# A change to a kernel

A Trainium2 kernel in raw Bass. Each change is traced through the code before it is run; then its result is given, and at the end why.

## The inputs

From the reference program:

~~~python
D_MODEL = 1024
BATCH = 1
SEQ = 128
DEPTH = 2
DEC_BATCH = 1
DEC_SEQ = 512
PAST_LEN = 256
GRID_W = 64
GLA_HEADS = 4
GLA_DV = D_MODEL // 8
GLA_DK = GLA_DV // 2
GLA_RANK = 16
GLA_TAU = 16.0
GLA_CHUNK = 32
GMLP_CHUNK = 128
GMLP_CH = 128
GMLP_GROUPS = (D_MODEL // 2) // GMLP_CH
ATTN_HEADS = 8
ATTN_KV_HEADS = 2
ATTN_HEAD_DIM = 64
ATTN_GROUP = ATTN_HEADS // ATTN_KV_HEADS
WINDOW = 128
ATTN_BLOCK = 128
ROPE_BASE = 10000.0
BRANCH_W = D_MODEL // 2
N_BRANCH = 3
N_GROUPS = 4
EXPERTS_PER_GROUP = 4
N_EXPERTS = N_GROUPS * EXPERTS_PER_GROUP
TOP_K_IN_GROUP = 2
EXPERT_FF = D_MODEL // 4
LN_EPS = 1e-5
IN_WIDTHS = (GLA_HEADS * GLA_DK, GLA_HEADS * GLA_DK, GLA_HEADS * GLA_DV, GLA_HEADS * GLA_DV,
             GLA_RANK, GLA_RANK, 2 * GMLP_GROUPS * GMLP_CH,
             ATTN_HEADS * ATTN_HEAD_DIM, ATTN_KV_HEADS * ATTN_HEAD_DIM, ATTN_KV_HEADS * ATTN_HEAD_DIM,
             N_BRANCH * D_MODEL)
IN_COLS = sum(IN_WIDTHS)
F32 = jnp.float32
~~~

The reference program's inputs, by name, type and shape:

~~~text
x_prompt: float32 [1, 128, 1024]
x_sample: float32 [1, 512, 1024]
state_gla: float32 [1, 2, 2, 4, 64, 128]
cache_k: float32 [1, 2, 256, 2, 64]
cache_v: float32 [1, 2, 256, 2, 64]
c: float32 [1, 1024]
c_ctx: float32 [1024]
ada_w: float32 [2, 1024, 6144]
ada_b: float32 [2, 6144]
w_in: float32 [2, 1024, 6432]
gla_gate_w: float32 [2, 2, 16, 256]
gla_gate_b: float32 [2, 2, 256]
gla_norm_g: float32 [2, 512]
gmlp_ln_g: float32 [2, 512]
gmlp_ln_b: float32 [2, 512]
gmlp_ws: float32 [2, 4, 128, 128]
gmlp_bs: float32 [2, 4, 128]
attn_sink: float32 [2, 8]
w_branch: float32 [2, 3, 512, 1024]
w_out: float32 [2, 1024, 1024]
ln1_g: float32 [2, 1024]
ln1_b: float32 [2, 1024]
ln2_g: float32 [2, 1024]
ln2_b: float32 [2, 1024]
router_group_w: float32 [2, 1024, 4]
router_group_b: float32 [2, 4]
router_expert_w: float32 [2, 1024, 16]
router_expert_b: float32 [2, 16]
expert_w_gate: float32 [2, 16, 1024, 256]
expert_w_up: float32 [2, 16, 1024, 256]
expert_w_down: float32 [2, 16, 256, 1024]
~~~

## The kernel

This version passes the check below. Parts that the changes do not touch are left out, as marked.

~~~python
from contextlib import ExitStack
import numpy as np
import concourse.bass as bass
from concourse import mybir
F32, I32, BF16 = mybir.dt.float32, mybir.dt.int32, mybir.dt.bfloat16
ALU, ACT, AXL = mybir.AluOpType, mybir.ActivationFunctionType, mybir.AxisListType
P = 128
D = 1024
KD = D // P
DEPTH = 2
T = 5
TOK = T * P
# ... lines 13 to 20 left out
ALPHA = (2.0 * DEPTH) ** 0.25
# ... lines 22 to 45 left out
def build_tables():
# ... lines 47 to 153 left out
    for n, (key, eng) in enumerate(jobs):
        count[eng] += 1
        number[key] = n
        moved[key] = (eng, count[eng])
    assert len(blocks) % RING == 0
    return jobs, number, moved, blocks, moe_block
# ... lines 160 to 165 stand in the diff
                      ("tile", TILES)):
    CONST[_name] = (_at, _width)
    _at += _width
CONST_W = _at
def const_tile():
# ... lines 171 to 175 left out
    put("ident", r == q)
# ... lines 177 to 206 left out
def build_program(nc, A):
    with ExitStack() as ctx:
        def sb(name, width, dt=F32, parts=P):
            return ctx.enter_context(nc.sbuf_tensor(name, [parts, width], dt))
        per_layer = []
        def sem(name):
            per_layer.append(ctx.enter_context(nc.semaphore(name)))
            return per_layer[-1]
# ... lines 215 to 220 left out
        ar = sb("ar", 11904)
# ... lines 222 to 225 left out
        w2 = sb("w2", 512)
# ... lines 227 to 232 left out
        st = sb("st", 64)
# ... lines 234 to 238 left out
        ident = cst("ident")
# ... lines 240 to 243 left out
        x3 = xr[:, :].rearrange("p (t d) -> p t d", t=T)
# ... lines 245 to 251 left out
        aqk = ar[:, 0:2560].rearrange("p (c t) -> p c t", c=4)
        t1 = ar[:, 0:2560].rearrange("p (c t v) -> p c t v", c=4, t=T)
        pbuf = [ar[:, 641 * i:641 * (i + 1)] for i in range(4)]
        pTbuf = [ar[:, 2564 + 640 * i:3204 + 640 * i] for i in range(4)]
        bufA, bufM, bufB = (ar[:, 2560 + 640 * i:3200 + 640 * i] for i in range(3))
        gsb = [ar[:, 2560 + 512 * i:3072 + 512 * i] for i in range(2)]
        tmp5 = ar[:, 3584:4224]
        ktok = [ar[:, 4480 + 640 * i:5120 + 640 * i] for i in range(2)]
        kvt = ar[:, 5760:7040].rearrange("p (t c) -> p t c", t=T)
        kT = ar[:, 7040:8320].rearrange("p (g t) -> p g t", g=KV_HEADS)
        kcT = ar[:, 8320:8832].rearrange("p (g t) -> p g t", g=KV_HEADS)
        ckn = ar[:, 8832:9088].rearrange("p (a c) -> p a c", a=2)
        cvn = ar[:, 9088:9344].rearrange("p (a c) -> p a c", a=2)
        lr = ar[:, 9344:9984]
        sq = [ar[:, 9984 + 640 * i:10624 + 640 * i] for i in range(2)]
        wsn = ar[:, 9984:10496].rearrange("p (g s) -> p g s", g=4)
        spare = ar[:, 11264:11392]
        s0 = ar[:, 11392:11904].rearrange("p (c v) -> p c v", c=4)
        sig = sq
        gtmp = lr
# ... lines 272 to 277 stand in the diff
        for name, width in (("lg", T * LOGITS), ("ge", 20), ("G", 20), ("gx", 20), ("gm", 5), ("gs", 5), ("gp", 5),
                            ("es", 20), ("e2", 20), ("E1", 20), ("E2", 20), ("m1", 5), ("m2", 5), ("dq", 5),
                            ("w1", 5), ("w2", 5), ("big", 80), ("M1", 80), ("M2", 80), ("M", 80), ("rk", 96),
                            ("cmp", 80), ("nt", 16), ("end", 16), ("base", 16), ("pos", 10), ("ex", TILES + 1),
                            ("exc", TILES * NE), ("pairs", TILES // 2)):
            R[name] = ar[:, at:at + width]
# ... lines 284 to 291 left out
        yg = [[(hT, br)[w][:, D * t:D * (t + 1)] for w in range(2)] for t in range(T)]
        ysum = [mg[:, D * (2 + i):D * (3 + i)] for i in range(2)]
# ... lines 294 to 298 left out
        PS = ctx.enter_context(nc.psum_tensor("PS", [P, 4, 1024], F32))
# ... lines 300 to 303 left out
        start_in, const_in, x_in_sem, x_copied, w2_zero, zeroed = (
            ctx.enter_context(nc.semaphore(n)) for n in ("start_in", "const_in", "x_in", "x_copied", "w2_zero", "zeroed"))
        filled, act_moved, dve_moved = sem("filled"), sem("act_moved"), sem("dve_moved")
        landed = [sem(f"landed{i}") for i in range(RING)]
        vectors_in, gates_in, mixer_in, router_in = (sem(n) for n in ("vectors_in", "gates_in", "mixer_in", "router_in"))
        act_step, dve_step = sem("act_step"), sem("dve_step")
        acc_ready = sem("acc_ready")
        abs_done, softplus, decay_ready, exp_ready, qk_ready = (
            sem(n) for n in ("abs_done", "softplus", "decay_ready", "exp_ready", "qk_ready"))
        var_ready, std_ready, vn_ready = sem("var_ready"), sem("std_ready"), sem("vn_ready")
        rope_ready, states_in, square_ready, bra_ready = (
            sem(n) for n in ("rope_ready", "states_in", "square_ready", "bra_ready"))
        exp_done, p_ready = sem("exp_done"), sem("p_ready")
        merged, brb_ready, x_back, ln_rows = sem("merged"), sem("brb_ready"), sem("x_back"), sem("ln_rows")
        x1_done, h2_ready, masks_ready, route_ready, scattered = (
            sem(n) for n in ("x1_done", "h2_ready", "masks_ready", "route_ready", "scattered"))
        gexp_in, gexp = sem("gexp_in"), sem("gexp")
        silu_ready = sem("silu_ready")
        xg_in = [sem(f"xg_in{i}") for i in range(2)]
        y_stored = [sem(f"y_stored{i}") for i in range(2)]
        yg_in = [[sem(f"yg_in{t}{w}") for w in range(2)] for t in range(T)]
        experts_done = sem("experts_done")
# ... lines 326 to 333 stand in the diff
        MOVED_SEM = {"A": act_moved, "D": dve_moved}
        def slot(key):
            return PS[:, NUMBER[key] % 4, :]
        def wait_filled(eng, key, more=0):
# ... lines 338 to 370 left out
        def row_sums(step, block, sums):
            w = block.rearrange("p (k c) -> p k c", k=KD)
            for k in range(KD):
                for c in range(2):
# ... lines 375 to 377 left out
                    else:
                        last = nc.vector.scalar_tensor_tensor(out=out, in0=w[:, k, :], scalar=scalar, in1=out, op0=ALU.mult, op1=ALU.add)
# ... lines 380 to 388 left out
        def first_mod(b, ps):
            return nc.vector.tensor_tensor(mod3[:, 2 * b:2 * b + 2, :], ps[:, 0:4].rearrange("p (f c) -> p f c", c=2),
                                           vec[:, V_NEXT + 2 * b:V_NEXT + 2 * b + 2].unsqueeze(2).to_broadcast([P, 2, 2]), ALU.add)
        with nc.Block() as block:
# ... lines 393 to 402 left out
            def _(sp):
                for b in range(MOD_FIRST):
                    if b >= RING:
                        sp.wait_ge(start_filled, b - RING + 2)
                    if b == 1:
                        sp.wait_ge(start_in, 16 * 4)
                    sp.dma_start(ring[:, b % RING * BLK:(b % RING + 1) * BLK].rearrange("p (k c) -> p k c", k=KD),
                                 A["ada_w"][0, :, 256 * b:256 * (b + 1)].rearrange("(k p) c -> p k c", p=P)).then_inc(start_landed[b % RING], 16)
            @block.gpsimd
            def _(pool):
                pool.memset(w2[:, :], 0.0).then_inc(w2_zero, 1)
                pool.wait_ge(start_landed[3], 16)
                pool.dma_start(x3, x_in.rearrange("(t p) d -> p t d", p=P)).then_inc(x_in_sem, 16)
# ... lines 416 to 439 left out
            def _(dve):
                def bias_added(b):
                    dve.wait_ge(start_filled, b + 2)
                    first_mod(b, PS[:, (b + 1) % 4, :]).then_inc(start_moved, 1)
                dve.wait_ge(start_filled, 1)
                nc.vector.tensor_copy(vec[:, 0:V_ADA], PS[:, 0, 0:V_ADA]).then_inc(start_moved, 1)
# ... lines 446 to 455 left out
                nc.vector.tensor_scalar(mod[:, 16:32], mod[:, 16:32], 1.0, None, ALU.add).then_inc(start_moved, 1)
        with nc.Fori(0, DEPTH) as l:
            with nc.Block() as block:
# ... lines 459 to 473 left out
                def _(sp):
                    for n, (name, _) in enumerate(BLOCKS[:MOE_BLOCK]):
                        if n >= RING:
                            wait_filled(sp, BLOCKS[n - RING][1])
                        src = block_source(l, name)
                        k, c = src.shape[1], src.shape[2]
                        sp.dma_start(ring_slot(name)[:, 0:k * c].rearrange("p (k c) -> p k c", k=k), src)\
                            .then_inc(landed[n % RING], 16)
                    sp.wait_ge(route_ready, 1)
                    def strip_load(e, s):
                        strip = ring[:, 3 * s * BLK:(3 * s + 2) * BLK].rearrange("p (k c) -> p k c", k=KD)
                        sp.dma_start(strip[:, :, 0:FF], A["expert_w_gate"][l, e, :, :].rearrange("(k p) f -> p k f", p=P))\
                            .then_inc(landed[3 * s], 16)
                        sp.dma_start(strip[:, :, FF:2 * FF], A["expert_w_up"][l, e, :, :].rearrange("(k p) f -> p k f", p=P))\
                            .then_inc(landed[3 * s + 1], 16)
                    def down_load(e, s):
                        sp.dma_start(ring[:, (3 * s + 2) * BLK:(3 * s + 3) * BLK].rearrange("p (k c) -> p k c", k=2),
                                     A["expert_w_down"][l, e, :, :].rearrange("(k p) d -> p k d", p=P))\
                            .then_inc(landed[3 * s + 2], 16)
                    def rows_load(tile, s):
                        sp.dma_start(xg[s], rows[bass.ds(P * tile, P), :]).then_inc(xg_in[s], 16)
                    for s in range(2):
                        e = sp.value_load(exi[0:1, s:s + 1], min_val=0, max_val=NE - 1)
                        strip_load(e, s)
                        if s == 0:
                            sp.wait_ge(scattered, 16 * 2 * T)
                        rows_load(s, s)
                        down_load(e, s)
                    wait_filled(sp, ("xg", 0))
                    rows_load(2, 0)
                    pairs = sp.value_load(exi[0:1, TILES:TILES + 1], min_val=1, max_val=TILES // 2)
                    with sp.Fori(1, TILES // 2) as i:
                        with sp.If(i < pairs):
                            more = 2 * PER_TILE * (i - 1)
                            for s in range(2):
                                e = sp.value_load(exi[0:1, bass.ds(2 * i + s, 1)], min_val=0, max_val=NE - 1)
                                wait_filled(sp, ("gu", s), more)
                                strip_load(e, s)
                                wait_filled(sp, ("xg", s + 1), more)
                                rows_load(2 * i + s + 1, (s + 1) % 2)
# ... lines 514 to 520 stand in the diff
                    yield vst[V_ADA:V_NORM, :], A["ada_b"][l, :].rearrange("(r c) -> r c", c=P)
                    yield vst[V_NORM:V_GB, :], A["gla_norm_g"][l, :].rearrange("(r c) -> r c", c=P)
                    yield vst[V_GB:V_ROWS, :], A["gla_gate_b"][l, :, :].rearrange("d (r c) -> (d r) c", c=P)
                    yield vst[V_NEXT:V_ADA, :], A["ada_b"][next_layer, 0:2 * D].rearrange("(r c) -> r c", c=P)
# ... lines 525 to 541 left out
                def _(pool):
                    pool.wait_ge(w2_zero, 1)
                    for h in range(2):
                        for d in range(2):
                            pool.dma_start(w2[64 * h + RANK * d:64 * h + RANK * (d + 1), 256 * d:256 * (d + 1)], A["gla_gate_w"][l, d, :, :])\
# ... lines 547 to 558 left out
                    pool.dma_start(A["new_k"][l, :, :], kvt[:, 0, 0:P]).then_inc(kv_out, 16)
                    pool.dma_start(A["new_v"][l, :, :], kvt[:, 0, P:2 * P]).then_inc(kv_out, 16)
                    for c in range(4):
                        wait_moved(pool, ("kv", c))
                        pool.dma_start(A["new_state"][l, c // 2, 2 * (c % 2):2 * (c % 2) + 2, :, :].rearrange("h k v -> (h k) v"),
                                       t1[:, c, 0, :]).then_inc(kv_out, 16)
                    pool.wait_ge(kv_out, 16 * 6)
# ... lines 566 to 570 left out
                    for v, (vector, cond) in enumerate(((0, 1), (0, 0), (2, 1), (2, 0), (1, 1), (1, 0))):
                        pool.dma_start(bcA[:, v, :] if v < 2 else bcB[:, v - 2, :], mod_rows[vector, cond, :].partition_broadcast(P))\
# ... lines 573 to 575 left out
                    pool.dma_start(x3, y_out.rearrange("(t p) d -> p t d", p=P)).then_inc(x_back, 16)
                    pool.dma_start(bcA[:, 2, :], A["ln1_g"][l, :].partition_broadcast(P)).then_inc(ln_rows, 16)
                    pool.dma_start(bcA[:, 3, :], A["ln1_b"][l, :].partition_broadcast(P)).then_inc(ln_rows, 16)
                    pool.wait_ge(x1_done, T)
                    pool.wait_ge(ln_rows, 16 * 2)
                    pool.dma_start(bcA[:, 2, :], A["ln2_g"][l, :].partition_broadcast(P)).then_inc(ln_rows, 16)
                    pool.dma_start(bcA[:, 3, :], A["ln2_b"][l, :].partition_broadcast(P)).then_inc(ln_rows, 16)
                    pool.wait_ge(zeroed, 16)
                    for cond in range(2):
                        pool.dma_start(bcA[:, 1 - cond, :], mod_rows[3, cond, :].partition_broadcast(P)).then_inc(mod_rows_in, 16)
# ... lines 586 to 591 left out
                    pool.wait_ge(experts_done, 1)
                    pool.wait_ge(ln_rows, 16 * 4)
                    for t in range(T):
                        for w in range(2):
# ... lines 596 to 602 stand in the diff
                        pool.wait_ge(x2_scaled, t + 1)
                        nc.gpsimd.tensor_tensor(x, x, bcA[:, 3, :], ALU.add).then_inc(x2_done, 1)
                    pool.wait_ge(mod_rows_in, 16 * 8)
                    for t in range(T):
                        for w in range(2):
                            pool.wait_ge(yg_in[t][w], 16)
                @block.tensor
                def _(pe):
                    def mm(out, lhsT, rhs, start, stop):
                        return nc.tensor.matmul(out, lhsT, rhs, start=start, stop=stop, skip_group_check=True)
                    def turn(out, in_):
                        n = in_.shape[0]
                        return nc.tensor.transpose(out, in_, ident[0:n, 0:n])
                    def feature_major(key, w, rhs3, cols, k0=0):
                        ps = wait_slot(pe, key)
                        k_n = w.shape[1]
                        m = cols.stop - cols.start
                        for h in range(2):
                            for k in range(k_n):
                                last = mm(ps[0:m, 512 * h:512 * h + HALF], w[:, k, cols], rhs3[:, k0 + k, HALF * h:HALF * (h + 1)],
                                          k == 0, k == k_n - 1)
                        last.then_inc(filled, 1)
                    def token_major(key, w, lhs3, t):
                        ps = wait_slot(pe, key)
                        n = w.shape[2]
                        for k in range(KD):
                            last = mm(ps[:, 0:n], lhs3[:, k, P * t:P * (t + 1)], w[:, k, :], k == 0, k == KD - 1)
# ... lines 630 to 634 left out
                    for k in range(KD):
                        ps = wait_slot(pe, ("hT", k))
                        for t in range(T):
                            last = turn(ps[:, P * t:P * (t + 1)], x3[:, t, P * k:P * (k + 1)])
# ... lines 639 to 646 left out
                    for k in range(KD):
                        for h in range(2):
                            last = mm(ps[64 * h:64 * h + 32, 0:HALF], w[:, k, :], h3[:, k, HALF * h:HALF * (h + 1)], k == 0, k == KD - 1)
                    last.then_inc(filled, 1)
                    for name, col in (("aq", C_AQ), ("ak", C_AK)):
                        w = view(wait_block(pe, ("win", col, 256)), KD)
                        for c in range(2):
                            feature_major((name, c), w, h3, slice(P * c, P * (c + 1)))
                    wait_moved(pe, ("lr",))
                    pe.wait_ge(gates_in, 16 * 4)
                    for c in range(4):
                        ps = wait_slot(pe, ("z", c))
                        for h in range(2):
                            rank = slice(64 * h, 64 * h + 32)
                            last = mm(ps[:, 512 * h:512 * h + HALF], w2[rank, P * c:P * (c + 1)], lr[rank, 0:HALF], True, True)
# ... lines 662 to 666 left out
                    for name, col in (("ag", C_AG), ("u", C_U), ("cq", C_CQ)):
                        for c in range(4):
                            if c % 2 == 0:
                                w = view(wait_block(pe, ("win", col + P * c, 256)), KD)
                            feature_major((name, c), w, h3, slice(P * (c % 2), P * (c % 2) + P))
# ... lines 672 to 680 left out
                    for g in range(KV_HEADS):
                        for a in range(2):
                            for half in range(2):
                                last = mm(ps[64 * half:64 * half + 64, 256 * g + P * a:256 * g + P * (a + 1)],
# ... lines 685 to 694 left out
                    def swapped(c):
# ... lines 696 to 698 left out
                        mm(ps[:, 0:4 * P], cst("swap"), src, True, True).then_inc(filled, 1)
# ... lines 700 to 829 left out
                    def router_product(t):
                        wait_moved(pe, ("h2T", t))
                        ps = wait_slot(pe, ("lgT", t))
                        for k in range(KD):
                            last = mm(ps[0:LOGITS, 0:P], rw[:, LOGITS * k:LOGITS * (k + 1)], h3[:, k, P * t:P * (t + 1)],
# ... lines 835 to 838 left out
                    for t in range(T + 2):
                        for cb in range(4 if t < T else 0):
                            ps = wait_slot(pe, ("y", t, cb))
                            for k in range(KD):
                                last = mm(ps[:, 0:256], mg3[:, k, P * t:P * (t + 1)], w[cb][:, k, :], k == 0, k == KD - 1)
                            last.then_inc(filled, 1)
                        if t >= 2:
                            pe.wait_ge(h2_ready, t - 1)
# ... lines 847 to 860 left out
                    for t in range(T + 1):
                        for u in range(min(t + 1, T)):
                            last = mm(ps[:, NE * t:NE * (t + 1)], counting[:, P:2 * P] if u == t else counting[:, 0:P],
                                      chosen[:, NE * u:NE * (u + 1)], u == 0, u == min(t, T - 1))
                    last.then_inc(filled, 1)
                    def gate_up(j, n):
# ... lines 867 to 871 left out
                        for k in range(KD):
                            last = mm(ps[:, 0:2 * FF], xgT[j % 2][:, k, :], strip[:, k, :], k == 0, k == KD - 1)
                        last.then_inc(filled, 1)
                    def down(j, n):
# ... lines 876 to 878 left out
                        for half in range(2):
                            for f in range(2):
                                last = mm(ps[:, 512 * half:512 * (half + 1)], hidT[j % 2][:, f, :], w[:, f, 512 * half:512 * (half + 1)],
# ... lines 882 to 908 left out
                    with pe.Fori(1, TILES // 2) as i:
                        with pe.If(i < pairs):
                            for j in range(2, 4):
                                gate_up(j, i - 1)
                                rows_turned(j + 1, i - 1)
# ... lines 914 to 919 stand in the diff
                    def f(out, in_, func, **kw):
                        return nc.scalar.activation(out, in_, func, **kw)
                    def moved(instruction):
# ... lines 923 to 925 left out
                    def root(t, before):
                        act.wait_ge(var_ready, before + t + 1)
                        f(st[:, 40 + t:41 + t], st[:, 13 + 2 * t:14 + 2 * t], ACT.Sqrt, bias=eps).then_inc(std_ready, 1)
                    for k in range(1, KD, 2):
                        ps = wait_filled(act, ("hT", k))
                        f(h3[:, k, 0:P], ps[:, 0:P], ACT.Identity, scale=mod3[:, 8 + k, 1:2], bias=mod3[:, k, 1:2])
                        moved(f(h3[:, k, P:TOK], ps[:, P:TOK], ACT.Identity, scale=mod3[:, 8 + k, 0:1], bias=mod3[:, k, 0:1]))
                    ps = wait_filled(act, ("lr",))
                    f(lr[0:32, 0:HALF], ps[0:32, 0:HALF], ACT.Copy)
                    moved(f(lr[64:96, 0:HALF], ps[64:96, 0:HALF], ACT.Copy))
                    for c in range(2):
                        ps = wait_filled(act, ("aq", c))
                        moved(f(tok2(aqk[:, c, :]), ps2(ps), ACT.Copy, scale=DK ** -0.5))
                    wait_moved(act, ("vec",))
                    for c in range(4):
# ... lines 941 to 943 left out
                        f(tok2(bufA), ps2(ps), ACT.Abs, bias=vec[:, V_GB + c:V_GB + c + 1]).then_inc(abs_done, 1)
                        act.wait_ge(abs_done, c + 1)
                        step(f(bufA, bufA, ACT.Exp, scale=-1.0))
                        f(bufA, bufA, ACT.Ln, bias=1.0).then_inc(softplus, 1)
                        name, dst = ("vtok", vtok) if c < 2 else ("av", av)
                        for t in range(T):
                            ps = wait_filled(act, (name, c % 2, t))
                            moved(f(dst[:, t, 256 * (c % 2):256 * (c % 2 + 1)], ps[:, 0:256], ACT.Gelu_apprx_tanh if c < 2 else ACT.Copy))
                        act.wait_ge(decay_ready, c + 1)
                        f(bufA, bufB, ACT.Exp, scale=1.0 / GLA_TAU)
                        f(bufM, bufB, ACT.Exp, scale=-1.0 / GLA_TAU)
                        f(er[:, 15 * c:15 * c + 15], er[:, 15 * c:15 * c + 15], ACT.Exp, scale=1.0 / GLA_TAU).then_inc(exp_ready, 1)
# ... lines 956 to 959 left out
                    f(st[:, 40:45], st[:, 12:22].rearrange("p (t v) -> p t v", v=2)[:, :, 1], ACT.Sqrt, bias=eps).then_inc(std_ready, 1)
# ... lines 961 to 964 left out
                    moved(f(wsT[:, :], ps[:, 0:512], ACT.Copy))
                    ps = wait_filled(act, ("kcT",))
                    moved(f(kcT.rearrange("p g t -> p (g t)"), ps[:, 0:512], ACT.Copy))
                    for c in range(4):
# ... lines 969 to 971 left out
                        moved(f(ktok[c % 2], ps[:, 0:TOK], ACT.Copy))
                    for p in range(PAIRS):
                        for t in range(T):
                            ps = wait_filled(act, ("o", p, t))
                            moved(f(oT[:, 2 * p:2 * p + 2, P * t:P * (t + 1)], ps.rearrange("p (j t) -> p j t", j=2)[:, :, 0:P], ACT.Copy))
# ... lines 977 to 980 left out
                    def head_roots(heads):
                        for h in heads:
                            ps = wait_filled(act, ("ms", h))
                            step(f(tok2(sq[h % 2]), ps2(ps), ACT.Ln, scale=1.0 / DV, bias=eps))
                        for h in heads:
                            moved(f(sq[h % 2], sq[h % 2], ACT.Exp, scale=-0.5))
# ... lines 987 to 989 left out
                    for u in range(UNITS // 2 + 1):
# ... lines 991 to 994 left out
                        for i in (2 * u, 2 * u + 1):
                            if i < UNITS:
                                keys = keys_of(i // HEADS) + 1
                                wait_moved(act, ("s", i))
                                f(pbuf[i % 4][:, 0:keys], pbuf[i % 4][:, 0:keys], ACT.Exp, scale=-1.0, bias=sm[:, i % 4:i % 4 + 1],
                                  accum_out=sm[:, 4 + i % 4:5 + i % 4]).then_inc(exp_done, 1)
                        for i in (2 * u - 2, 2 * u - 1):
                            if 0 <= i < UNITS:
# ... lines 1003 to 1006 left out
                                moved(f(pTbuf[i % 4][:, 0:keys], ps[:, 0:keys], ACT.Copy))
# ... lines 1008 to 1017 left out
                    def logits_moved(t):
                        ps = wait_filled(act, ("lgT", t))
                        moved(f(lgT[:, P * t:P * (t + 1)], ps[0:LOGITS, 0:P], ACT.Copy))
                    for t in range(T + 2):
                        if t < T:
                            root(t, T)
                        if t >= 2:
                            u = t - 2
                            ps = wait_filled(act, ("h2T", u))
                            moved(f(h3[:, :, P * u:P * (u + 1)], ps.rearrange("p (k t) -> p k t", k=KD), ACT.Copy))
                        if t >= 3:
                            logits_moved(t - 3)
                    logits_moved(T - 1)
                    act.wait_ge(gexp_in, 1)
# ... lines 1032 to 1037 stand in the diff
                    def hidden_moved(s, more):
                        ps = wait_filled(act, ("ht", s), more)
                        moved(f(hidT[s % 2], ps[:, 0:2 * P].rearrange("p (f s) -> p f s", f=2), ACT.Copy))
                    def rows_stored(s, more, stores, tile):
                        ps = wait_filled(act, ("dn", s), more)
                        act.wait_ge(y_stored[s % 2], 16 * stores + 16)
                        moved(f(ys[s % 2], ps, ACT.Copy))
                        wait_moved(act, ("dn", s), moved_more)
                        act.dma_start(rows[bass.ds(P * tile, P), :], ys[s % 2]).then_inc(y_stored[s % 2], 16)
                    for s in range(2):
                        act.sem_inc(y_stored[s], 16)
# ... lines 1049 to 1061 left out
                                rows_stored(1 + s, more, i - 1 + s, 2 * i - 1 + s)
                                hidden_moved(2 + s, more)
                    moved_more = 4 * (pairs - 1)
                    rows_stored(1, 2 * PER_TILE * (pairs - 1) - 2, pairs - 1, 2 * pairs - 1)
# ... lines 1066 to 1083 stand in the diff
                    V = nc.vector
                    def moved(instruction):
                        instruction.then_inc(dve_moved, 1)
                    def bc(ap, shape):
                        return ap.to_broadcast(shape)
                    def tt(out, a, b, op):
                        return V.tensor_tensor(out, a, b, op)
                    def stats(x, t, width):
                        parts = width // 512
                        for i in range(parts):
                            last = V.bn_stats(st[:, 6 * i:6 * i + 6], x[:, 512 * i:512 * (i + 1)])
                        step(last)
                        V.bn_aggr(st[:, 12 + 2 * t:14 + 2 * t], st[:, 0:6 * parts]).then_inc(var_ready, 1)
                        dve.wait_ge(var_ready, var_before + t + 1)
                    def normalise(x, t):
                        step(V.tensor_scalar(x, x, st[:, 12 + 2 * t:13 + 2 * t], st[:, 50 + t:51 + t], ALU.subtract, ALU.mult))
# ... lines 1100 to 1106 left out
                    def modulation(b):
# ... lines 1108 to 1113 left out
                        if vector == 2:
                            moved(V.tensor_scalar(dst, ps[0:2, 0:256], 1.0, None, ALU.add))
                        else:
                            moved(V.tensor_copy(dst, ps[0:2, 0:256]))
                    for k in range(0, KD, 2):
                        ps = wait_filled(dve, ("hT", k))
                        V.tensor_scalar(h3[:, k, 0:P], ps[:, 0:P], mod3[:, 8 + k, 1:2], mod3[:, k, 1:2], ALU.mult, ALU.add)
                        moved(V.tensor_scalar(h3[:, k, P:TOK], ps[:, P:TOK], mod3[:, 8 + k, 0:1], mod3[:, k, 0:1], ALU.mult, ALU.add))
# ... lines 1122 to 1127 left out
                    for c in range(4):
# ... lines 1129 to 1131 left out
                        moved(V.tensor_scalar(tok2(bufM), ps2(ps), vec[:, V_GB + c:V_GB + c + 1], 0.0, ALU.add, ALU.min))
# ... lines 1133 to 1135 left out
                        if d == 0:
                            step(V.tensor_tensor_scan(bufB, cst("run"), bufM, 0.0, ALU.mult, ALU.add))
                        else:
                            step(V.tensor_tensor_scan(bufB[:, ::-1], cst("run"), bufM[:, ::-1], 0.0, ALU.mult, ALU.add))
# ... lines 1140 to 1151 left out
                    for t in range(T):
                        stats(vtok[:, t, :], t, 512)
                    dve.wait_ge(std_ready, 1)
                    step(V.reciprocal(st[:, 50:55], st[:, 40:45]))
# ... lines 1156 to 1162 left out
                    tt(vtok, vtok, bc(lnb.unsqueeze(1), [P, T, 512]), ALU.add).then_inc(vn_ready, 1)
# ... lines 1164 to 1173 left out
                    def rotated(c):
# ... lines 1175 to 1179 left out
                        tt(x, x, tmp5[:, 0:4 * P], ALU.add).then_inc(rope_ready, 1)
                        dve.wait_ge(rope_ready, c + 1)
                    for g in range(4):
                        ps = wait_filled(dve, ("mix", g))
                        bias = bc(bsb[:, P * g:P * (g + 1)].unsqueeze(1), [P, T, P])
# ... lines 1185 to 1224 left out
                    dve.wait_ge(kv_out, 16 * 6)
# ... lines 1226 to 1279 left out
                    for t in range(T + 1):
                        if t < T:
                            for cb in range(4):
                                cols = slice(256 * cb, 256 * (cb + 1))
                                ps = wait_filled(dve, ("y", t, cb))
                                moved(tt(ytmp, ps[:, 0:256], bcA[:, 0 if t == 0 else 1, cols], ALU.mult))
                                wait_moved(dve, ("y", t, cb))
                                step(V.scalar_tensor_tensor(out=x3[:, t, cols], in0=x3[:, t, cols], scalar=ALPHA, in1=ytmp,
                                                               op0=ALU.mult, op1=ALU.add))
                            stats(x3[:, t, :], t, D)
                        if t:
                            u = t - 1
                            dve.wait_ge(std_ready, 1 + u + 1)
                            step(V.reciprocal(st[:, 50 + u:51 + u], st[:, 40 + u:41 + u]))
                            normalise(x3[:, u, :], u)
                            step(tt(x3[:, u, :], x3[:, u, :], bcA[:, 2, :], ALU.mult))
                            tt(x3[:, u, :], x3[:, u, :], bcA[:, 3, :], ALU.add).then_inc(x1_done, 1)
                            c = 0 if u == 0 else 1
                            dve.wait_ge(x1_done, u + 1)
                            step(tt(h2[:, u, :], x3[:, u, :], bcB[:, c, :], ALU.mult))
                            tt(h2[:, u, :], h2[:, u, :], bcB[:, 2 + c, :], ALU.add).then_inc(h2_ready, 1)
                    ps = wait_filled(dve, ("logit",))
                    lg = R["lg"].rearrange("p (t c) -> p t c", t=T)
                    moved(tt(lg, ps[:, 0:32 * T].rearrange("p (t c) -> p t c", c=32)[:, :, 0:LOGITS],
                             bc(rb[:, :].unsqueeze(1), [P, T, LOGITS]), ALU.add))
# ... lines 1305 to 1314 left out
                    step(V.tensor_reduce(es3, big.rearrange("p t g e -> p t e g"), AXL.X, ALU.add))
                    step(V.tensor_reduce(R["m1"], es3, AXL.X, ALU.max))
                    one_hot(R["E1"], es3, R["m1"], EG)
                    step(V.scalar_tensor_tensor(out=R["e2"], in0=R["E1"], scalar=-BIG, in1=R["es"], op0=ALU.mult, op1=ALU.add))
# ... lines 1319 to 1321 left out
                    step(tt(R["big"][:, 0:T * EG], R["E1"], R["E2"], ALU.add))
# ... lines 1323 to 1334 left out
                    step(V.tensor_reduce(R["nt"], cmp3, AXL.X, ALU.add))
                    step(V.tensor_tensor_scan(R["end"], cst("ones")[:, 0:NE], R["nt"], 0.0, ALU.mult, ALU.add))
# ... lines 1337 to 1339 left out
                    step(tt(rk3, rk3, bc(R["base"].unsqueeze(1), [P, T, NE]), ALU.add))
                    pos3 = R["pos"].rearrange("p (t w) -> p t w", w=2)
                    for w, name in enumerate(("M1", "M2")):
                        m3 = R[name].rearrange("p (t e) -> p t e", t=T)
                        step(tt(m3, m3, rk3, ALU.mult))
                        step(V.tensor_reduce(pos3[:, :, w], m3, AXL.X, ALU.add))
# ... lines 1346 to 1348 left out
                    step(V.tensor_reduce(R["ex"][:, 0:TILES], exc, AXL.X, ALU.add))
                    step(V.tensor_scalar(R["pairs"], cst("tile")[:, 0:TILES // 2], 2.0, R["end"][:, NE - 1:NE], ALU.mult, ALU.is_lt))
                    step(V.tensor_reduce(R["ex"][:, TILES:TILES + 1], R["pairs"], AXL.X, ALU.add))
                    V.tensor_scalar(exi[:, :], R["ex"], float(NE - 1), None, ALU.min).then_inc(route_ready, 1)
                    dve.wait_ge(gexp, 2)
                    step(V.tensor_reduce(R["gs"], ge, AXL.X, ALU.add))
                    step(V.reciprocal(R["gp"], R["gs"]))
                    step(V.tensor_scalar(R["gs"], R["dq"], 1.0, None, ALU.add))
# ... lines 1357 to 1362 stand in the diff
                    def hidden(s, more, tile):
                        ps = wait_filled(dve, ("gu", s), more)
                        dve.wait_ge(silu_ready, tile + 1)
                        moved(tt(hid, ps[:, FF:2 * FF], silu, ALU.mult))
# ... lines 1367 to 1370 left out
                    pairs = dve.value_load(exi[0:1, TILES:TILES + 1], min_val=1, max_val=TILES // 2)
                    with dve.Fori(1, TILES // 2) as i:
                        with dve.If(i < pairs):
                            more = 2 * PER_TILE * (i - 1)
# ... lines 1375 to 1400 stand in the diff
            nc.all_engine_barrier()
def launch_arrays(nc, arrays):
    A = {}
# ... lines 1404 to 1421 left out
~~~

## The check

Each version is built for the chip and then run in the instruction-level simulator with its race detector on. The run must end, and the outputs must be finite and agree with the reference within bounds. A version can fail by a data race, a semaphore race, a deadlock, NaN or inf, wrong values, a read of memory that it has not written, or a refusal by the build. The simulator fills memory that was never written with NaN and refuses most reads of bytes that still belong to an earlier tile. The race detector takes semaphore waits and drains, with what follows from them, as order. Queue order serves between TensorE's matmuls and transposes, except in the row-tile case below; on another engine it does not order a compute instruction's write after an earlier compute instruction's read, whatever the distance. It also counts as data races, when nothing orders them, two engines on one PSUM bank and 32-partition quadrant, reads included; two matmuls from different row tiles of one tiling mode into one bank and quadrant; and two Pool instructions in which different Q7 cores both read or both write the same 16 partitions, the cores being counted from each operand's start partition. A wait on an engine's compute instruction covers its earlier compute instructions. Most reads of SBUF or PSUM bytes last written under another tensor's name are refused, padding included.

## Change 1, to the kernel above

~~~diff
--- before.py
+++ after.py
@@ -160,6 +160,7 @@
 JOBS, NUMBER, MOVED, BLOCKS, MOE_BLOCK = build_tables()
 BLOCK_NO = {name: n for n, (name, _) in enumerate(BLOCKS)}
 PER_TILE = 4
+POOLED = 3
 CONST, _at = {}, 0
 for _name, _width in (("ident", P), ("pick", 3), ("ones", P), ("before", P), ("gla_mask", 2 * P), ("att_mask", 7 * P), ("swap", P),
                       ("cos", 4 * P), ("sin", 4 * P), ("run", TOK), ("eps", 1), ("over", 5), ("first", 4),
@@ -272,6 +273,7 @@
         bcA = ar[:, 0:4096].rearrange("p (v d) -> p v d", v=4)
         acc = [ar[:, 8192 + 512 * i:8704 + 512 * i] for i in range(2)]
         bcB = ar[:, 4096:8192].rearrange("p (v d) -> p v d", v=4)
+        diag = ar[:, 4096:4096 + 2 * T * P].rearrange("p (t w s) -> p t w s", t=T, w=2)
         ytmp = ar[:, 8192:8448]
         R = {}
         at = 8448
@@ -326,8 +328,9 @@
         x2_last = sem("x2_last")
         x2_scaled, places_ready = sem("x2_scaled"), sem("places_ready")
         mod_stored, mod_rows_in = sem("mod_stored"), sem("mod_rows_in")
-        first_scaled, rs_ready, x_norm = sem("first_scaled"), sem("rs_ready"), sem("x_norm")
-        yg_used, x2_done, out_stored, kv_out = sem("yg_used"), sem("x2_done"), sem("out_stored"), sem("kv_out")
+        x_scaled, rs_ready, x_norm = sem("x_scaled"), sem("rs_ready"), sem("x_norm")
+        sums_free, sum_filled, sum_moved, diag_ready = (sem(n) for n in ("sums_free", "sum_filled", "sum_moved", "diag_ready"))
+        x2_done, out_stored, kv_out = sem("x2_done"), sem("out_stored"), sem("kv_out")
         start_moved, start_filled, start_acc, start_step, cond_ready = (
             ctx.enter_context(nc.semaphore(n)) for n in ("start_moved", "start_filled", "start_acc", "start_step", "cond_ready"))
         start_landed = [ctx.enter_context(nc.semaphore(f"start_landed{i}")) for i in range(RING)]
@@ -514,7 +517,10 @@
                                 wait_filled(sp, ("dn", s), more)
                                 down_load(e, s)
                     for t in range(T):
-                        sp.wait_ge(x2_done if t < T - 1 else x2_last, t + 1 if t < T - 1 else 1)
+                        if t < POOLED:
+                            sp.wait_ge(x2_done, t + 1)
+                        else:
+                            sp.wait_ge(x2_last, t + 1 - POOLED)
                         sp.dma_start(y_out[P * t:P * (t + 1), :], x3[:, t, :]).then_inc(out_stored, 16)
                     sp.wait_ge(out_stored, 16 * T)
                 def vector_loads(l):
@@ -596,7 +602,7 @@
                             pool.indirect_dma_start(yg[t][w], None, rows,
                                                     bass.IndirectOffsetOnAxis(ap=posi[:, 2 * t + w:2 * t + w + 1], axis=0))\
                                 .then_inc(yg_in[t][w], 16)
-                    for t in range(T - 1):
+                    for t in range(POOLED):
                         x = x3[:, t, :]
                         pool.wait_ge(x_norm, t + 1)
                         nc.gpsimd.tensor_tensor(x, x, bcA[:, 2, :], ALU.mult).then_inc(x2_scaled, 1)
@@ -914,6 +920,18 @@
                                 down(j - 1, i - 1)
                                 hidden_turned(j, i - 1)
                     down(1, pairs - 1)
+                    pe.wait_ge(sums_free, 1)
+                    pe.wait_ge(diag_ready, 1)
+                    for t in range(T):
+                        for w in range(2):
+                            pe.wait_ge(yg_in[t][w], 16)
+                        if t >= 4:
+                            pe.wait_ge(sum_moved, t - 3)
+                        for h in range(2):
+                            cols = slice(512 * h, 512 * (h + 1))
+                            for w in range(2):
+                                last = mm(PS[:, t % 4, cols], diag[:, t, w, :], yg[t][w][:, cols], w == 0, w == 1)
+                        last.then_inc(sum_filled, 1)
                 @block.scalar
                 def _(act):
                     step = Steps(act, act_step)
@@ -1032,6 +1050,9 @@
                     f(R["ge"], R["ge"], ACT.Exp).then_inc(gexp, 1)
                     act.wait_ge(gexp_in, 2)
                     f(R["dq"], R["dq"], ACT.Exp).then_inc(gexp, 1)
+                    for t in range(T):
+                        act.wait_ge(h2_ready, t + 1)
+                        f(x3[:, t, :], x3[:, t, :], ACT.Copy, scale=ALPHA).then_inc(x_scaled, 1)
                     def silu_of(s, more):
                         ps = wait_filled(act, ("gu", s), more)
                         f(silu, ps[:, 0:FF], ACT.Silu).then_inc(silu_ready, 1)
@@ -1066,18 +1087,11 @@
                     for s in range(2):
                         act.wait_ge(y_stored[s], 16 * pairs + 16)
                     act.sem_inc(experts_done, 1)
-                    for t in range(T + 1):
-                        if t < T:
-                            act.wait_ge(yg_in[t][0], 16)
-                            if t >= 2:
-                                act.wait_ge(yg_used, t - 1)
-                            f(ysum[t % 2], yg[t][0], ACT.Copy, scale=R["w1"][:, t:t + 1]).then_inc(first_scaled, 1)
-                        if t:
-                            u = t - 1
-                            root(u, 2 * T)
-                            act.wait_ge(rs_ready, u + 1)
-                            f(x3[:, u, :], x3[:, u, :], ACT.Identity, scale=st[:, 50 + u:51 + u], bias=st[:, 56 + u:57 + u])\
-                                .then_inc(x_norm, 1)
+                    for t in range(T):
+                        root(t, 2 * T)
+                        act.wait_ge(rs_ready, t + 1)
+                        f(x3[:, t, :], x3[:, t, :], ACT.Identity, scale=st[:, 50 + t:51 + t], bias=st[:, 56 + t:57 + t])\
+                            .then_inc(x_norm, 1)
                 @block.vector
                 def _(dve):
                     step = Steps(dve, dve_step)
@@ -1357,6 +1371,10 @@
                     step(V.reciprocal(R["gs"], R["gs"]))
                     step(tt(R["w1"], R["gp"], R["gs"], ALU.mult))
                     step(tt(R["w2"], R["w1"], R["dq"], ALU.mult))
+                    for t in range(T):
+                        for w, name in enumerate(("w1", "w2")):
+                            last = V.tensor_scalar(diag[:, t, w, :], ident, R[name][:, t:t + 1], None, ALU.mult)
+                    last.then_inc(diag_ready, 1)
                     def rows_moved(s, more):
                         ps = wait_filled(dve, ("xg", s), more)
                         moved(V.tensor_copy(xgT[s % 2], ps.rearrange("p (k s) -> p k s", k=KD)))
@@ -1375,26 +1393,27 @@
                             for s in range(2):
                                 hidden(2 + s, more, 2 * i + s)
                                 rows_moved(3 + s, more)
+                    dve.sem_inc(sums_free, 1)
                     var_before = 2 * T
                     dve.wait_ge(mod_rows_in, 16 * 8)
                     dve.wait_ge(ln_rows, 16 * 4)
+                    dve.wait_ge(x_scaled, T)
                     for t in range(T):
-                            x, out = x3[:, t, :], ysum[t % 2]
-                            dve.wait_ge(first_scaled, t + 1)
-                            dve.wait_ge(yg_in[t][1], 16)
-                            step(V.scalar_tensor_tensor(out=out, in0=yg[t][1], scalar=R["w2"][:, t:t + 1], in1=out,
-                                                        op0=ALU.mult, op1=ALU.add))
-                            step(tt(out, out, bcA[:, 0 if t == 0 else 1, :], ALU.mult))
-                            V.scalar_tensor_tensor(out=x, in0=x, scalar=ALPHA, in1=out, op0=ALU.mult, op1=ALU.add).then_inc(yg_used, 1)
-                            dve.wait_ge(yg_used, t + 1)
-                            stats(x, t, D)
-                            dve.wait_ge(std_ready, 1 + T + t + 1)
-                            step(V.reciprocal(st[:, 50 + t:51 + t], st[:, 40 + t:41 + t]))
-                            V.scalar_tensor_tensor(out=st[:, 56 + t:57 + t], in0=st[:, 12 + 2 * t:13 + 2 * t], scalar=-1.0,
-                                                   in1=st[:, 50 + t:51 + t], op0=ALU.mult, op1=ALU.mult).then_inc(rs_ready, 1)
-                    dve.wait_ge(x_norm, T)
-                    step(tt(x, x, bcA[:, 2, :], ALU.mult))
-                    tt(x, x, bcA[:, 3, :], ALU.add).then_inc(x2_last, 1)
+                        x, out = x3[:, t, :], ysum[t % 2]
+                        dve.wait_ge(sum_filled, t + 1)
+                        tt(out, PS[:, t % 4, :], bcA[:, 0 if t == 0 else 1, :], ALU.mult).then_inc(sum_moved, 1)
+                        dve.wait_ge(sum_moved, t + 1)
+                        step(tt(x, x, out, ALU.add))
+                        stats(x, t, D)
+                        dve.wait_ge(std_ready, 1 + T + t + 1)
+                        step(V.reciprocal(st[:, 50 + t:51 + t], st[:, 40 + t:41 + t]))
+                        V.scalar_tensor_tensor(out=st[:, 56 + t:57 + t], in0=st[:, 12 + 2 * t:13 + 2 * t], scalar=-1.0,
+                                               in1=st[:, 50 + t:51 + t], op0=ALU.mult, op1=ALU.mult).then_inc(rs_ready, 1)
+                    for t in range(POOLED, T):
+                        x = x3[:, t, :]
+                        dve.wait_ge(x_norm, t + 1)
+                        step(tt(x, x, bcA[:, 2, :], ALU.mult))
+                        tt(x, x, bcA[:, 3, :], ALU.add).then_inc(x2_last, 1)
             nc.gpsimd.dma_reset()
             for semaphore in per_layer:
                 nc.gpsimd.sem_clear(semaphore)
~~~

### Trace

1. The diff, hunk by hunk.
 - `POOLED = 3` is a new constant.
 - `diag` is a view of `ar[:, 4096:5376]`, laid over `bcB` (4096:8192).
 - Semaphores: `first_scaled` and `yg_used` go; `x_scaled`, `sums_free`, `sum_filled`, `sum_moved` and `diag_ready` come.
 - SP stores tiles 0 to 2 on `x2_done` and tiles 3 and 4 on `x2_last`.
 - Pool's final affine runs for 3 tiles instead of 4.
 - PE gains ten diagonal products, as 20 matmuls into `PS[:, t % 4, :]`.
 - ACT gains a scaling of `x3` by ALPHA and loses the first scaling of `yg`.
 - DVE gains the `diag` writes, `dve.sem_inc(sums_free, 1)`, a PSUM read in the tail, and the affine for tiles 3 and 4.

2. Arithmetic of the sum. `diag[:, t, w, :]` is `ident` times a per-partition scalar, so row p holds w(p) at column p. `lhsT.T @ rhs` gives w1·yg0 + w2·yg1 per row. The old code gave `w1*yg0 + w2*yg1`, then times `bcA`, plus ALPHA·x. The new code gives PS·`bcA`, then `x + out` with x already scaled. The results agree. The zeros of `diag` multiply gathered rows only, and each `yg` tile is filled by a gather that PE awaits with `pe.wait_ge(yg_in[t][w], 16)`.

3. Operand rules. Each matmul has fp32 operands in SBUF, K = M = 128, and 512 output columns. A slot of `PS` is 1024 fp32, or two banks, and `cols` for h = 0 and 1 are one bank each. Start is set at w == 0, so each bank's bits are cleared once and its group closes before the other bank opens. The tail `tt` takes one PSUM input and one SBUF input, which the Trainium skill's PSUM page allows (at most one tensor input from PSUM).

4. Does writing `diag` over `bcB` meet an earlier read? The last printed reader is `tt(h2[:, u, :], ..., bcB[:, 2 + c, :], ...)` on DVE. Many `step(...)` instructions follow in the routing, and `dve.wait_ge(gexp, 2)` comes later still. `Steps` itself is not printed, but it is used throughout as an increment with a wait, which covers earlier DVE instructions. R starts at 8448 and `diag` ends at 5376, so R is untouched. Lines 284 to 291, which place other buffers, are left out, so overlap with those cannot be judged. `w1` and `w2` are stepped before use, and `diag_ready` rides on the last of ten writes, which covers the other nine for PE.

5. ACT's `f(x3[:, t, :], ..., scale=ALPHA)` waits `h2_ready >= t + 1`. That increment is on the second h2 instruction, after the last printed DVE read of `x3[:, t, :]`. It runs before `silu_of`, and DVE has issued all five h2 tiles by then, so nothing is circular. DVE waits `x_scaled >= 5` before `step(tt(x, x, out, ALU.add))`. This closes.

6. Tail counts.
 - `var_ready`: `root(t, 2 * T)` waits 10 + t + 1, and DVE's `stats` supplies 11 to 15.
 - `std_ready`: DVE waits 1 + 5 + t + 1, giving 7 to 11, and ACT's roots give 1 + 5 + 5 in all.
 - `rs_ready` and `x_norm` run 1 to 5 in order.
 - Pool handles t = 0, 1, 2, and `x2_done` reaches 3, which SP awaits as 1, 2, 3.
 - DVE handles t = 3, 4, waiting `x_norm` 4 and 5. `x2_last` reaches 2, and SP awaits 1, 2.
 - `ysum[t % 2]` at t = 2 is rewritten after the t = 0 add, which is stepped.
No deadlock shows.

7. PE's reuse inside the new loop: t = 4 returns to slot 0 and waits `sum_moved >= 1`, which the t = 0 read of `PS[:, 0, :]` increments. Slots 1 to 3 are used once. DVE's reads wait `sum_filled >= t + 1`. This is ordered.

8. What held the four slots before the first product? PE's printed loop body runs `gate_up(j)`, `rows_turned(j + 1)`, `down(j - 1)`, `hidden_turned(j)`, then after the loop `down(1, pairs - 1)`. With four jobs per tile, gu, xg, dn and ht each keep one slot modulo 4.
 - dn and ht are read by ACT. Each `rows_stored` has a `wait_moved` before its DMA; ACT waits `y_stored` before `experts_done`, and Pool's gathers follow that. `yg_in` therefore covers all ACT's reads, silu included.
 - gu is read by DVE in `hidden`. The hidden rows feed `hidden_turned`, then ACT, then the last `down`, so its read is before PE's end.
 - xg is read by DVE in `rows_moved`.

9. Follow the last xg. On the final loop trip DVE runs `hidden(2)`, `rows_moved(3)`, `hidden(3)`, `rows_moved(4)`. PE has issued `rows_turned(4)` for a row tile that no later `gate_up` uses. The copy `moved(V.tensor_copy(xgT[s % 2], ps...))` reads a full 1024-wide slot and increments `dve_moved`. Who waits for that count? The next job in that slot or the next `gate_up` would, and neither comes. The last `down` follows an earlier dn and the hidden tile, both moved by ACT, though its wait lines 876 to 878 are left out. ACT's stores and `experts_done` say nothing about this DVE copy, since it stands after `hidden(3)` on the queue.

10. Is `sums_free` the closing line? It reads `dve.sem_inc(sums_free, 1)`, a standalone increment right after the Fori, with no wait on `dve_moved` before it. The Trainium skill's PSUM page says semaphore operations are executed by the sequencer, which waits only for earlier instructions to be dispatched, and that such a trailing increment is not a completion signal; a drain or an increment on the instruction is. The existing `act.sem_inc(experts_done, 1)` differs: it stands behind explicit `act.wait_ge(y_stored[s], ...)`. So `sums_free` can rise while the copy still reads the slot.

11. Could another wait order it? `diag_ready` is older than the copy. `sum_moved >= 1`, needed only at t = 4, would cover it, but the four slots 0 to 3 are written before that, the xg slot among them. No printed line says that the end of `dve.Fori` or `dve.If` drains the engine, and the Trainium skill does not say. The PE write of the xg slot and DVE's read of it are thus on the same banks and all four quadrants with nothing between. In practice the output store and the gathers come in between, but that distance is not an order.

12. Other places. The next layer's use of `PS` and `ar` lies behind the barrier at the layer's end. `x2_done` and `x2_last` each have one incrementing engine. The count of semaphores grows by three; their total cannot be formed from the printed lines.

13. Weighing: values, counts, operand rules and the `diag` bytes look sound. The one open path is the last `rows_moved` copy against the new matmuls in its slot, guarded only by a sequencer increment. A detector that counts semaphore waits and drains should report it on any schedule, as a PSUM race between PE and DVE. The doubt left is whether `sem_inc` is built as something that completes after earlier DVE work, or whether the loop's end drains. The forecast is a data race.

Verdict before the run: it fails with a data race (chance of passing: 33 in 100).

### Result

The version failed with a data race.

~~~text
PsumBankConflict: PSUM bank conflict (core 0): PE WRITE(PS) and the earlier DVE READ(PS) both use PSUM bank 4, partitions 0-31, and nothing orders them: the earlier instruction is DVE instruction #1081 and engine PE is only synchronized with DVE instructions through #1080.
Prior Instruction I-6355 : DVE TensorCopy wait:S[filled]>=R[DVE_tmp_6352] out=[dt.float32@mg_set:[[5120, 128], [1, 1024]]] in=[dt.float32@PS_set+2048:[[4096, 128], [1, 1024]]]  update:S[dve_moved]++1
Current Instruction I-3880 :  PE Matmult wait:S[yg_in21]>=16 out=[dt.float32@PS_set+2048:[[4096, 128], [1, 512]]] in=[dt.float32@hT_set+2048:[[5120, 128], [1, 512]], dt.float32@ar_set+4608:[[11904, 128], [1, 128]]] start_tensor_calc=True stop_tensor_calc=False tile_size=(128, 128) tile_position=(0, 0) 
Prior Instruction Traceback:
  File 
~~~

## Trying a fix

Steps 9 to 11 found this fault. DVE instruction #1081, I-6355, is the last `rows_moved` copy, reading slot 2 (bank 4). PE's I-3880, waiting `yg_in21`, writes that slot while synchronized only through #1080, because `dve.sem_inc(sums_free, 1)` follows no wait on `dve_moved`.

~~~diff
--- before.py
+++ after.py
@@ -1394,4 +1394,5 @@
                                 hidden(2 + s, more, 2 * i + s)
                                 rows_moved(3 + s, more)
+                    wait_moved(dve, ("xg", 2), 4 * (pairs - 1))
                     dve.sem_inc(sums_free, 1)
                     var_before = 2 * T
~~~

Each loop trip makes four DVE moves, two `hidden` and two `rows_moved`, and its last is `("xg", 4)`, two tiles past `("xg", 2)`. The new wait therefore counts through the last copy, also when `pairs` is 1, and `sums_free` then rises after it. The risk is the left-out job table and `wait_moved`: a count too high would deadlock, one too low would leave the race. ACT's use of `moved_more = 4 * (pairs - 1)` supports the arithmetic. A later hidden fault remains possible. Chance of passing: 82 in 100.

The patched version passed the check.

The run bears out that the missing order was between the last `rows_moved` copy and PE's products; the patched version was not run on a chip. The patch cures the fault: `sums_free` now rises only once `dve_moved` has counted that copy. The count rests on a guess, as the forecast says: `("xg", 2)` as the last move before the loop stands in left-out lines. The change keeps all its parts, and the early `diag` writes stay.

## Why change 1 failed

The deciding rule is on the Trainium skill's PSUM page: a semaphore operation runs on the sequencer, which waits only for dispatch of earlier instructions, while an update attached to an engine instruction fires on its completion.

Before the change the tail did not touch PSUM, so after the last copy nothing wrote its slot until the barrier at the layer's end.

On a chip the same missing order could raise `PSUM_COLLISION`. PE's write also waits for the output stores and gathers, which likely outlast the copy, so actual harm is unclear (not run).

The trace in hindsight. The forecast was right, and steps 9 and 10 decided it. Recounted, one detail is false: step 1 says that DVE gains the affine for tiles 3 and 4, but the old tail already did tile 4's on DVE after `dve.wait_ge(x_norm, T)`, so only tile 3's is new. The verdict does not rest on it. Step 8's fixed slots and step 9's "both moved by ACT" lean partly on left-out job tables and wait lines; the message places the copy's slot at 2. Step 4 leans on the unprinted `Steps`. The failing run settles the two doubts of step 13: for the checker neither `sem_inc` nor the loop's end covers the copy. The patched version keeps the `sem_inc` and passes once a wait on the copy's own count stands before it. Step 11's exclusion of `sum_moved` also holds, since the reported write is at t = 2.

To carry over. When a change lets PE reuse PSUM slots after a loop, find the last read of each slot and check that PE's wait rests, directly or through other waits, on an increment attached to that read or to a later compute instruction of the same engine, or on a drain after the read. A standalone `sem_inc` serves only behind a wait on such an increment or behind such a drain.
